# A change to a kernel

A Trainium2 kernel in raw Bass. Each change is traced through the code before it is run; then its result is given, and at the end why.

## The inputs

From the reference program:

~~~python
D_MODEL = 1024
BATCH = 1
SEQ = 256
DEPTH = 2
N_A_LAYERS = (DEPTH + 1) // 2
N_B_LAYERS = DEPTH // 2
N_DENSE = (DEPTH + 1) // 2
N_MOE = DEPTH // 2
MLA_HEADS = 8
QK_NOPE = 128
QK_ROPE = 64
V_HEAD = 128
Q_LORA = 384
KV_LORA = 256
ROPE_THETA = 10000.0
Q_BLOCK = 128
SWA_HEADS = 16
SWA_KV_HEADS = 2
SWA_HEAD_DIM = 64
WINDOW = 128
BLOCK = 128
REL_BUCKETS = 32
REL_MAX_DIST = 128
D_FF = 2816
N_EXPERTS = 8
TOP_K = 2
D_FF_EXPERT = 3584
EPS = 1e-6
NEG_INF = -1e30
kernel_name = "yoco_mla_swa_sink_t5_moe_trunk"
_drawn_inputs = setup_inputs
def setup_inputs(seed: int = 0) -> dict:
    key = jax.random.key(seed)
    ks = iter(jax.random.split(key, 40))
    f32 = jnp.float32
    def w(shape, fan_in):
        return jax.random.normal(next(ks), shape, f32) * (fan_in ** -0.5)
    def gain(shape):
        return 1.0 + 0.1 * jax.random.normal(next(ks), shape, f32)
    def small(shape, s=0.02):
        return s * jax.random.normal(next(ks), shape, f32)
    x = jax.random.normal(next(ks), (BATCH, SEQ, D_MODEL), f32)
    offset = jax.random.randint(next(ks), (BATCH, 1), 0, 1024, dtype=jnp.int32)
    positions = (offset + jnp.arange(SEQ, dtype=jnp.int32)[None, :]).astype(jnp.int32)
    kvw = SWA_KV_HEADS * SWA_HEAD_DIM
    return {
        "x": x,
        "positions": positions,
        "mla_w_in": w((N_A_LAYERS, D_MODEL, Q_LORA + KV_LORA + QK_ROPE), D_MODEL),
        "mla_g_q": gain((N_A_LAYERS, Q_LORA)),
        "mla_g_kv": gain((N_A_LAYERS, KV_LORA)),
        "mla_w_uq": w((N_A_LAYERS, Q_LORA, MLA_HEADS * (QK_NOPE + QK_ROPE)), Q_LORA),
        "mla_w_ukv": w((N_A_LAYERS, KV_LORA, MLA_HEADS * (QK_NOPE + V_HEAD)), KV_LORA),
        "mla_w_o": w((N_A_LAYERS, MLA_HEADS * V_HEAD, D_MODEL), MLA_HEADS * V_HEAD),
        "kv_g": gain((D_MODEL,)),
        "kv_w": w((D_MODEL, 2 * kvw), D_MODEL),
        "kv_b": small((2 * kvw,)),
        "swa_w_q": w((N_B_LAYERS, D_MODEL, SWA_HEADS * SWA_HEAD_DIM), D_MODEL),
        "swa_b_q": small((N_B_LAYERS, SWA_HEADS * SWA_HEAD_DIM)),
        "swa_sinks": small((N_B_LAYERS, SWA_HEADS), 0.5),
        "swa_w_o": w((N_B_LAYERS, SWA_HEADS * SWA_HEAD_DIM, D_MODEL), SWA_HEADS * SWA_HEAD_DIM),
        "swa_b_o": small((N_B_LAYERS, D_MODEL)),
        "rel_bias": small((REL_BUCKETS, SWA_HEADS), 0.5),
        "g_attn": gain((DEPTH, D_MODEL)),
        "g_ffn": gain((DEPTH, D_MODEL)),
        "ffn_w_gate": w((N_DENSE, D_MODEL, D_FF), D_MODEL),
        "ffn_w_up": w((N_DENSE, D_MODEL, D_FF), D_MODEL),
        "ffn_w_down": w((N_DENSE, D_FF, D_MODEL), D_FF),
        "moe_w_router": w((N_MOE, D_MODEL, N_EXPERTS), D_MODEL),
        "moe_w_gate": w((N_MOE, N_EXPERTS, D_MODEL, D_FF_EXPERT), D_MODEL),
        "moe_w_up": w((N_MOE, N_EXPERTS, D_MODEL, D_FF_EXPERT), D_MODEL),
        "moe_w_down": w((N_MOE, N_EXPERTS, D_FF_EXPERT, D_MODEL), D_FF_EXPERT),
        "g_final": gain((D_MODEL,)),
    }
def setup_inputs(seed=0):
    import zlib
    import numpy as np
    out = dict(_drawn_inputs(seed))
    spreads = {}
    factors = {'swa_b_q': 5.837, 'swa_sinks': 7.107}
    for name, (base, spread) in spreads.items():
        noise = np.random.default_rng([zlib.crc32(name.encode()), seed]).standard_normal(out[name].shape)
        drawn = base * np.exp(spread * noise) if base else spread * noise
        out[name] = __import__('jax').numpy.asarray(drawn.astype(out[name].dtype))
    for name, factor in factors.items():
        out[name] = (out[name] * factor).astype(out[name].dtype)
    return out
~~~

## The kernel

This version passes the check below. Parts that the changes do not touch are left out, as marked.

~~~python
from contextlib import ExitStack
import numpy as np
import concourse.bass as bass
from concourse import mybir
ALU = mybir.AluOpType
ACT = mybir.ActivationFunctionType
AX = mybir.AxisListType
F32 = mybir.dt.float32
F32R = mybir.dt.float32r
BF16 = mybir.dt.bfloat16
I32 = mybir.dt.int32
U32 = mybir.dt.uint32
P = 128
D = 1024
KD = D // P
S = 256
TT = S // P
# ... lines 18 to 31 left out
NE, DFE = 8, 3584
HALF_F = DFE // 2
CH = HALF_F // 4
TILES = HALF_F // P
GROUPS = ((0, 5), (5, 10), (10, TILES))
SLOTS = 96
NARROW = 64
REST = SLOTS - NARROW
SWEEPS = -(-S // SLOTS)
ITEMS_MAX = NE * SWEEPS
# ... lines 42 to 46 left out
FIRST_AT = 12
C_ID, C_TRI, C_ONE, C_MLA, C_WIN, C_IOTA = 0, 128, 256, 384, 768, 1024
C_E8 = C_IOTA + SLOTS
# ... lines 50 to 56 stand in the diff
MAGIC = 1.5 * 2.0 ** 23
TWO_PI = 2 * np.pi
C1 = float(np.float32(6.28125))
C2 = float(np.float32(np.round((TWO_PI - 6.28125) * 2 ** 20) / 2 ** 20))
C3 = float(np.float32(TWO_PI - 6.28125 - np.round((TWO_PI - 6.28125) * 2 ** 20) / 2 ** 20))
PI_LO = float(np.nextafter(np.float32(np.pi), np.float32(0)))
def constants():
    c = np.zeros((P, C_N), np.float32)
    r = np.arange(P)
    c[:, C_ID:C_ID + P] = np.eye(P)
    c[:, C_TRI:C_TRI + P] = r[:, None] < r[None, :]
    c[:, C_ONE:C_ONE + P] = 1.0
    causal = np.where(r[None, :] <= r[:, None], 0.0, NEG)
    c[:, C_MLA:C_MLA + P] = causal
    c[:, C_MLA + 2 * P:C_MLA + 3 * P] = causal
    c[:, C_WIN:C_WIN + P] = np.where(r[:, None] + P - r[None, :] < WINDOW, 0.0, NEG)
    c[:, C_WIN + P:C_WIN + 2 * P] = causal
    c[:, C_IOTA:C_IOTA + SLOTS] = np.arange(SLOTS)
    c[:, C_E8:C_E8 + NE] = np.arange(NE)
    exact = BUCKETS // 2
    log = [int(np.ceil(exact * 8.0 ** (j / 16) - 1e-9)) for j in range(1, BUCKETS - exact)]
    thr = [-1e9] + list(range(1, exact + 1)) + log
# ... lines 79 to 84 stand in the diff
        self.consts_loaded = sem("consts_loaded")
        self.x_loaded0 = sem("x_loaded0")
        self.x_loaded1 = sem("x_loaded1")
        self.smalls_loaded = sem("smalls_loaded")
        self.biasrows_loaded = sem("biasrows_loaded")
        self.rel_loaded = sem("rel_loaded")
# ... lines 91 to 103 left out
        self.ssq_ready = sem("ssq_ready")
        self.ms_ready = sem("ms_ready")
        self.rstd_ready = sem("rstd_ready")
        self.xn_ready = sem("xn_ready")
# ... lines 108 to 173 left out
        self.swo_mm = sem("swo_mm")
# ... lines 175 to 188 left out
        self.hh_ready = sem("hh_ready")
        self.tr_mm = sem("tr_mm")
        self.hhT_ready = sem("hhT_ready")
        self.down_mm = sem("down_mm")
# ... lines 193 to 198 stand in the diff
        self.xgT_ready_a = sem("xgT_ready_a")
        self.xgT_ready_v = sem("xgT_ready_v")
        self.selg_ready = sem("selg_ready")
# ... lines 202 to 204 left out
        self.h_added = sem("h_added")
def build(nc, x, positions, w_in, g_q, g_kv, w_uq, w_ukv, w_o, kv_g, kv_w, kv_b, swa_w_q, swa_b_q,
          swa_sinks, swa_w_o, swa_b_o, rel_bias, g_attn, g_ffn, f_gate, f_up, f_down, w_router,
          e_gate, e_up, e_down, g_final, consts, out):
    with ExitStack() as ctx:
        at = {}
        def sb(name, shape, dt=F32):
            t = ctx.enter_context(nc.sbuf_tensor(name, shape, dt))
            at[name] = nc.sbuf_base - 4 * int(np.prod(shape[1:]))
            return t
        def over(name, shape, under, columns):
            return nc.alloc_sbuf_tensor_at(name, shape, F32R, offset=at[under] + 4 * columns)
        ps = ctx.enter_context(nc.psum_tensor("ps", [P, 8, 512], F32))
        s = Semaphores(lambda name: ctx.enter_context(nc.semaphore(name)))
        slot_landed = [s.slot0, s.slot1, s.slot2, s.slot3, s.slot4, s.slot5, s.slot6]
        ring = sb("ring", [P, RING, SLOT])
        h = sb("h", [P, TT, D])
        xn = sb("xn", [P, TT, D])
        xT = sb("xT", [P, KD, S])
        xT2 = sb("xT2", [P, KD, S])
        arena = sb("arena", [P, 12288])
        cst = sb("cst", [P, C_N])
        vecs = sb("vecs", [V_N, P])
        vecT = sb("vecT", [P, V_N])
# ... lines 229 to 235 stand in the diff
        n_items = sb("n_items", [P, 2], I32)
        wide = sb("wide", [P, ITEMS_MAX], I32)
        order = sb("order", [P, NE], I32)
        place_of = sb("place_of", [P, 8, NE])
        place_of2 = sb("place_of2", [P, 8, NE])
        slots = sb("slots", [P, TT, ITEMS_MAX + 1])
        gates = sb("gates", [P, TT, ITEMS_MAX + 1])
        rt = sb("rt", [P, TT, 72])
        ridx = sb("ridx", [P, TT, 8], U32)
        ident = cst[:, C_ID:C_ID + P]
        def gcol(base, k):
            return vecT[:, base + k:base + k + 1]
        used = [0]
        def carve(n, pattern=None, **dims):
            v = arena[:, used[0]:used[0] + n]
            used[0] += n
            return v.rearrange(pattern, **dims) if pattern else v
        cq = carve(TT * QL, "p (t n) -> p t n", t=TT)
        ckv = carve(TT * KVL, "p (t n) -> p t n", t=TT)
        cqT = carve(3 * S, "p (k n) -> p k n", k=3)
        ckvT = carve(2 * S, "p (k n) -> p k n", k=2)
        qT = carve(MH * S, "p (k n) -> p k n", k=MH)
        qr = carve(TT * MH * ROPE, "p (t n) -> p t n", t=TT)
        qrT = carve(4 * S, "p (k n) -> p k n", k=4)
        krT = carve(S)
        kr = carve(TT * P, "p (t n) -> p t n", t=TT)
        probs = carve(MH * 3 * P, "p (k n) -> p k n", k=MH)
        pT = carve(2 * 3 * P, "p (k n) -> p k n", k=2)
        cosn = carve(TT * 2 * HALF, "p (t n) -> p t n", t=TT)
        ang = carve(6 * TT * HALF, "p (a t n) -> p a t n", a=6, t=TT)
        rtmp = carve(2 * MH * HALF, "p (a n) -> p a n", a=2)
        mstat = carve(MH * 8, "p (k n) -> p k n", k=MH)
        QK_BANK = (2, 3, 6, 7, 6, 7, 6, 7)
        kT = xn[:].rearrange("p t n -> p (t n)").rearrange("p (k n) -> p k n", k=MH)
        v_rows = xT[:].rearrange("p k n -> p (k n)").rearrange("p (t n) -> p t n", t=TT)
# ... lines 271 to 274 left out
        xT_hi = over("xT_hi", [P, KD, S], "xT", 0)
# ... lines 276 to 278 left out
        fhh = carve(2 * FC, "p (a n) -> p a n", a=2)
        fsg = carve(2 * FC, "p (a n) -> p a n", a=2)
        BIAS0 = used[0]
        bias0 = carve(AH * P, "p (k n) -> p k n", k=AH)
        bias1 = carve(AH * S, "p (k n) -> p k n", k=AH)
        onehot = sb("onehot", [P, 2, 3, P], BF16)
        assert used[0] <= 12288
        posq_i = sb("posq_i", [P, S], I32)
        posq = sb("posq", [P, S])
        posk_i = sb("posk_i", [P, 96], I32)
        posk = sb("posk", [P, 96])
        tabs_h = sb("tabs_h", [P, 2, 64])
        tabs = sb("tabs", [P, 64])
        tab_parts = sb("tab_parts", [P, 3, 64], BF16)
# ... lines 293 to 297 left out
        GATHER_BANK, DOWN_BANK = 4, 6
        Q_BANK = (0, 5, 5, 5)
        SCORE_BANK, SOUT_BANK = (2, 3, 4, 7), 6
        def head_at(n):
            return 4 * (n // 4) + (0, 2, 1, 3)[n % 4]
        sqT = carve(G * S, "p (k n) -> p k n", k=G)
# ... lines 304 to 310 stand in the diff
        soT = xT2
        bo_row = xn[:, 0, :]
        used[0] = 0
        sel = carve(TT * SLOTS, "p (t n) -> p t n", t=TT)
        selg = carve(TT * SLOTS, "p (t n) -> p t n", t=TT)
        sgt = carve(TT * P, "p (t n) -> p t n", t=TT)
        xgT = carve(KD * SLOTS, "p (k n) -> p k n", k=KD)
        hh = carve(HALF_F)
        sg = carve(2 * CH, "p (a n) -> p a n", a=2)
        hhT = carve(2 * TILES * SLOTS, "p (a j n) -> p a j n", a=2, j=TILES)
        ysb = carve(D)
        gfin = xT2[:].rearrange("p k n -> p (k n)")[:, 0:D]
# ... lines 323 to 450 left out
        def _(sp):
# ... lines 452 to 466 left out
            sp.dma_start(cst[:], consts).then_inc(s.consts_loaded, 16)
# ... lines 468 to 514 left out
            with sp.Fori(1, NE) as i:
                load_item(i, sp.value_load(order[0:1, bass.ds(i, 1)], min_val=0, max_val=NE - 1), False)
            items = sp.value_load(n_items[0:1, 0:1], min_val=NE, max_val=ITEMS_MAX)
            for sweep in range(1, SWEEPS):
                with sp.If(items > sweep * NE):
                    with sp.Fori(0, NE) as e:
                        load_item(e + sweep * NE, sp.value_load(order[0:1, bass.ds(e, 1)], min_val=0, max_val=NE - 1), False)
                with sp.Else():
                    sp.nop()
            sp.wait_ge(s.out_stored, 32)
        @block.gpsimd
        def _(pool):
# ... lines 527 to 533 stand in the diff
                more.append((posk_i[32 * kk:32 * kk + 32, 0:64], positions[0:1, 64 * kk:64 * kk + 64].to_broadcast([32, 64])))
                more.append((posk_i[32 * kk:32 * kk + 32, 64:96], positions[0:1, 32 * kk:32 * kk + 32].to_broadcast([32, 32])))
            done = [0]
            def rstd(dst, src, n=1):
                done[0] += 1
                pool.wait_ge(s.ms_ready, done[0])
                nc.gpsimd.tensor_tensor(stat[:, dst:dst + n], stat[:, src:src + n], cst[:, C_MH:C_MH + n], ALU.pow).then_inc(s.rstd_ready, 1)
# ... lines 541 to 551 left out
            for kk in range(4):
                c = slice(AH * kk, AH * kk + AH)
                pool.dma_start(tabs_h[32 * kk:32 * kk + 32, 0, c], rel_bias).then_inc(s.rel_loaded, 16)
                pool.dma_start(tabs_h[32 * kk + 1:32 * kk + 32, 1, c], rel_bias[0:31, :]).then_inc(s.rel_loaded, 16)
            rstd_rows()
# ... lines 557 to 567 stand in the diff
            pool.wait_ge(s.ahead_loaded, 32)
            pool.wait_ge(s.gu_read, 2)
            for n, m in enumerate(AHEAD):
# ... lines 571 to 573 left out
        def _(act):
            def squares(t):
                act.activation(xn[:, t, :], h[:, t, :], ACT.Square, accum_out=stat[:, t:t + 1]).then_inc(s.ssq_ready, 1)
            act.wait_ge(s.x_loaded0, 16)
            squares(0)
            act.wait_ge(s.x_loaded1, 16)
            squares(1)
            act.wait_ge(s.vecT_mm, 1)
            act.copy(vecT[:], ps[:, 0, 0:V_N]).then_inc(s.vecT_ready, 1)
# ... lines 583 to 585 left out
            for t in range(TT):
                act.wait_ge(s.latq_mm, t + 1)
                act.activation(cq[:, t, :], ps[:, 4 + t, 0:QL], ACT.Square, accum_out=stat[:, t:t + 1]).then_inc(s.ssq_ready, 1)
            for t in range(TT):
                act.wait_ge(s.latkv_mm, t + 1)
                act.activation(ckv[:, t, :], ps[:, 6 + t, 0:KVL], ACT.Square, accum_out=stat[:, 6 + t:7 + t]).then_inc(s.ssq_ready, 1)
            for u in range(8):
                if u == 2:
                    act.wait_ge(s.cT_mm, 2)
                    for k in range(2):
                        act.activation(ckvT[:, k, :], ps[:, 0, k * S:(k + 1) * S], ACT.Copy, scale=gcol(V_GKV, k)).then_inc(s.ckvT_ready, 1)
                    act.wait_ge(s.cT_mm, 3)
                    act.copy(krT, ps[:, 1, 0:S]).then_inc(s.krT_ready, 1)
                act.wait_ge(s.qk_mm, u + 1)
                dst = qT if u < 4 else kT
                act.copy(dst[:, 2 * (u % 4):2 * (u % 4) + 2, :], ps[:, QK_BANK[u], :].rearrange("p (k n) -> p k n", k=2)).then_inc(s.qk_ready, 1)
            for n in range(4):
                t, half = n // 2, n % 2
                act.wait_ge(s.ukv_v_mm, n + 1)
                act.copy(v_rows[:, t, half * 512:(half + 1) * 512], ps[:, n, :]).then_inc(s.v_ready, 1)
            for i in range(MH + 1):
                if i < MH:
                    act.wait_ge(s.negmax_ready, 2 * i + 2)
                    st = mstat[:, i, :]
                    act.activation(probs[:, i, 0:P], probs[:, i, 0:P], ACT.Exp, scale=MLA_SCALE, bias=st[:, 2:3],
                                   accum_out=st[:, 4:5]).then_inc(s.exp_ready, 1)
                    act.activation(probs[:, i, P:3 * P], probs[:, i, P:3 * P], ACT.Exp, scale=MLA_SCALE, bias=st[:, 3:4],
                                   accum_out=st[:, 5:6]).then_inc(s.exp_ready, 1)
                if i >= 1:
# ... lines 615 to 617 left out
                    act.copy(pT[:, (i - 1) % 2, :], ps[:, 4 + (i - 1) % 2, 0:3 * P]).then_inc(s.pT_ready, 1)
            def w_hi_part(q):
# ... lines 620 to 623 left out
                act.copy(hi, w).then_inc(s.whi_ready, 1)
            w_hi_part(0)
            w_hi_part(1)
            for t in range(TT):
                act.wait_ge(s.h_attn0, 2 * t + 2)
                squares(t)
                for b in range(2):
                    act.wait_ge(s.xg_ready, 2 * t + b + 1)
                    act.copy(xT_hi[:, 4 * b:4 * b + 4, t * P:(t + 1) * P], x_gained(t, b)).then_inc(s.xhi_ready, 1)
            for q in range(2, NU + 2):
# ... lines 634 to 643 left out
                for c, t in rows_T_of(q - 2):
# ... lines 645 to 647 left out
                    act.copy(hidden_T_place(fhhT_hi, c, t), hidden_T_bank(c, t)).then_inc(s.fhhT_hi_ready, 1)
# ... lines 649 to 652 left out
            act.activation(skT, ps[:, 4, 0:S], ACT.Identity, bias=gcol(V_KVB, 0)).then_inc(s.kT_ready, 1)
            for t in range(TT):
                act.wait_ge(s.sv_mm, t + 1)
                act.copy(sv[:, t, :], ps[:, 7 if t == 0 else 5, 0:P]).then_inc(s.sv_ready, 1)
            def sq_evac(u):
                act.wait_ge(s.sq_mm, u + 1)
                for j in range(2):
                    g = 2 * u + j
                    act.activation(sqT[:, g, :], ps[:, Q_BANK[u], j * S:(j + 1) * S], ACT.Identity, bias=gcol(V_BQ, g)).then_inc(s.sq_ready, 1)
            def sexp(i):
# ... lines 663 to 665 left out
                act.activation(bias0[:, i, :], bias0[:, i, :], ACT.Exp, bias=sstat[:, 1, 0, i:i + 1],
                               accum_out=sstat[:, 4, 0, i:i + 1]).then_inc(s.sexp_ready, 1)
                act.activation(bias1[:, i, :], bias1[:, i, :], ACT.Exp, bias=sstat[:, 1, 1, i:i + 1],
                               accum_out=sstat[:, 4, 1, i:i + 1]).then_inc(s.sexp_ready, 1)
            def spT_evac(n):
# ... lines 671 to 673 left out
                act.copy(spT[:, n % 4, :], ps[:, n % 2, 0:3 * P]).then_inc(s.spT_ready, 1)
            def swa_out(p):
                v = p % 2
                act.wait_ge(s.spv_mm, p + 1)
                act.copy(soT[:, 4 * v + p // 2, :], ps[:, SOUT_BANK, 0:S]).then_inc(s.soT_ready, 1)
# ... lines 679 to 705 left out
            spT_evac(14)
            spT_evac(15)
            swa_out(6)
# ... lines 709 to 715 stand in the diff
                c, a = n % 4, n % 2
                act.wait_ge(s.gu_mm, i * 8 + (n + 2))
                act.wait_ge(s.hh_ready, i * 8 + max(n - 1, 0) + 1)
# ... lines 719 to 723 left out
                act.activation(sg[64:SLOTS, a, :], ps[SLOTS:P, c, 0:CH], ACT.Silu).then_inc(s.sg_ready, 1)
            def hhT_evac(i, half, n, narrow):
                act.wait_ge(s.tr_mm, i * 6 + (3 * half + n + 2))
                m = NARROW if narrow else SLOTS
                j0, j1 = GROUPS[n]
                src = ps[:, T_BANK[half][n], 0:(j1 - j0) * SLOTS].rearrange("p (j n) -> p j n", j=j1 - j0)
                act.copy(hhT[:, half, j0:j1, 0:m], src[:, :, 0:m]).then_inc(s.hhT_ready, 1)
            act.sem_inc(s.sg_ready, 1)
# ... lines 732 to 741 stand in the diff
                act.wait_ge(s.sgt_mm, i + 2)
                act.copy(sgt[0:SLOTS].rearrange("p t n -> p (t n)"), ps[0:SLOTS, 7, 0:S]).then_inc(s.sgt_ready, 1)
                for half in range(2):
                    for c in range(4):
                        silu_part(i, 4 * half + c, narrow)
# ... lines 747 to 753 stand in the diff
                    return
                act.copy(ysb[NARROW:SLOTS, 512:1024], ps[SLOTS:P, DOWN_BANK, :]).then_inc(s.act_chain, 1)
                act.copy(ysb[0:SLOTS, 0:512], ps[0:SLOTS, DOWN_BANK, :]).then_inc(s.y_ready_a, 1)
            with act.Fori(0, items) as i:
                many = act.value_load(wide[0:1, bass.ds(i, 1)], min_val=0, max_val=1)
# ... lines 759 to 762 left out
            for t in range(TT):
                act.wait_ge(s.h_added, items * 4 + (2 * t + 3))
                act.activation(xT[:].rearrange("p k n -> p (k n)")[:, t * D:(t + 1) * D], h[:, t, :], ACT.Square,
                               accum_out=stat[:, t:t + 1]).then_inc(s.ssq_ready, 1)
            orow = out[0].rearrange("(t p) d -> t p d", p=P)
            for t in range(TT):
                act.wait_ge(s.xn_ready, 9 + t)
                act.dma_start(orow[t], xn[:, t, :]).then_inc(s.out_stored, 16)
        @block.tensor
        def _(pe):
            def rows_to_T(n, t, off):
                pe.wait_ge(s.xn_ready, 2 * n + t + 1)
                for k in range(KD):
                    mm = pe.transpose(ps[:, off + 2 * t + k // 4, (k % 4) * P:(k % 4 + 1) * P], xn[:, t, k * P:(k + 1) * P], ident)
# ... lines 777 to 779 left out
            pe.transpose(ps[:, 0, 0:V_N], vecs[:], ident[0:V_N, 0:V_N]).then_inc(s.vecT_mm, 1)
# ... lines 781 to 783 left out
            for name, bank, n, sem in (("win_q", 4, QL, s.latq_mm), ("win_kv", 6, KVL + ROPE, s.latkv_mm)):
                weights_here(pe, name)
                w = w_of(name)
                for t in range(TT):
                    pe.wait_ge(s.xT_ready, 2 * t + 2)
                    for k in range(KD):
                        mm = pe.matmul(ps[:, bank + t, 0:n], xT[:, k, t * P:(t + 1) * P], w[:, k, :],
# ... lines 791 to 952 left out
            def ffn_T(c, t):
# ... lines 954 to 957 left out
                bank = hidden_T_bank(c, t)
# ... lines 959 to 995 left out
            for t in range(TT):
# ... lines 997 to 1005 left out
                pe.matmul(ps[:, b, 0:P], cst[0:1, C_ONE:C_ONE + P], kvb_row[0:1, :], start=False, stop=True).then_inc(s.sv_mm, 1)
# ... lines 1007 to 1035 left out
            def sprobs_T(n):
# ... lines 1037 to 1042 left out
                pe.transpose(ps[:, n % 2, 2 * P:3 * P], bias1[:, i, P:2 * P], ident).then_inc(s.spT_mm, 1)
# ... lines 1044 to 1057 left out
            def swo_product(n, tiles, first, last):
# ... lines 1059 to 1063 left out
                if last:
                    mm.then_inc(s.swo_mm, 1)
# ... lines 1066 to 1107 left out
            swo_product(1, (2, 6), False, False)
            spv(7)
            swo_product(2, (2, 6), False, False)
# ... lines 1111 to 1116 stand in the diff
                    k = 4 * half + j
                    mm = pe.transpose(ps[:, HT_BANK[2 * t + half], j * P:(j + 1) * P], h[:, t, k * P:(k + 1) * P], ident)
                mm.then_inc(s.hT_mm, 1)
# ... lines 1120 to 1126 stand in the diff
            h_to_T(0, 0)
            h_to_T(0, 1)
            swo_product(3, range(4), True, False)
            h_to_T(1, 0)
            swo_product(3, range(4, KD), False, True)
# ... lines 1132 to 1139 stand in the diff
            pe.matmul(ps[:, 1, 0:8], tri, m0, start=True, stop=True)
            pe.matmul(ps[:, 1, 8:16], ones, m0, start=True, stop=False)
            pe.matmul(ps[:, 1, 8:16], tri, m1, start=False, stop=True).then_inc(s.route_cum_mm, 1)
            pe.matmul(ps[:, 3, 0:8], ones, m0, start=True, stop=False)
            pe.matmul(ps[:, 3, 0:8], ones, m1, start=False, stop=True).then_inc(s.route_cum_mm, 1)
            def gather():
                for k in range(KD):
                    for t in range(TT):
                        mm = pe.matmul(ps[:, GATHER_BANK + k // 4, (k % 4) * SLOTS:(k % 4 + 1) * SLOTS], xn[:, t, k * P:(k + 1) * P], sel[:, t, :],
# ... lines 1149 to 1152 left out
            def wide_step(bank, slots, left, right, first, last):
                thirds = [slots[:, 32 * j:32 * j + 32] for j in range(3)]
                for j in range(3):
                    pe.matmul(ps[32 * j:32 * j + 32, bank, :], thirds[j], left, start=first, stop=last)
                pe.matmul(ps[SLOTS:P, bank, :], thirds[2], right, start=first, stop=last)
                for j, cols in ((0, 0), (1, 0), (0, LASTQ), (1, LASTQ)):
                    q = 32 * j + cols // 4
                    mm = pe.matmul(ps[q:q + 32, bank + 1, 0:LASTQ], thirds[j], right[:, cols:cols + LASTQ], start=first, stop=last)
                return mm
            def wide_products(i, half, k, lhs, wg, wu):
# ... lines 1163 to 1169 left out
                def ups_of(c):
                    for j in range(3):
                        pe.matmul(ps[32 * j:32 * j + 32, c, 0:CH], thirds[j], wu[:, c * CH:(c + 1) * CH], start=first, stop=last)
                    mm = pe.matmul(ps[SLOTS:P, c, 0:CH], thirds[2], wg[:, c * CH:(c + 1) * CH], start=first, stop=last)
# ... lines 1174 to 1176 left out
                for c in (0, 2):
                    if first and half == 1:
                        pe.wait_ge(s.hh_ready, i * 8 + (c + 3))
# ... lines 1180 to 1183 left out
            def narrow_products(i, half, k, lhs, wg, wu):
                for c in range(4):
                    if k == 0 and half == 1:
                        pe.wait_ge(s.hh_ready, i * 8 + (c + 2))
# ... lines 1188 to 1193 left out
            def products(i, half, k, narrow):
# ... lines 1195 to 1197 left out
                if half == 0 and k == 0:
                    pe.wait_ge(s.xgT_ready_v, i + 2)
                if half == 0 and k == (4 if narrow else 0):
                    pe.wait_ge(s.xgT_ready_a, i + 2)
# ... lines 1202 to 1207 left out
            def scatter(i, t):
                if t == 0:
                    pe.wait_ge(s.y_ready_a, i + 1)
                    pe.wait_ge(s.y_ready_v, i + 1)
                    pe.wait_ge(s.sgt_ready, i + 1)
                for half in range(2):
                    j = 2 * t + half
                    if t == 1:
                        pe.wait_ge(s.h_added, i * 4 + (half + 2))
                    pe.matmul(ps[:, SCATTER_BANK[j], :], sgt[0:SLOTS, t, :], ysb[0:SLOTS, half * 512:(half + 1) * 512],
                              start=True, stop=True).then_inc(s.scat_mm, 1)
            def scatter_T(i):
                pe.wait_ge(s.selg_ready, i * 2 + 3)
                pe.wait_ge(s.h_added, i * 4 + 5)
                pe.transpose(ps[0:SLOTS, 7, 0:P], selg[:, 0, :], ident)
                pe.transpose(ps[0:SLOTS, 7, P:2 * P], selg[:, 1, :], ident).then_inc(s.sgt_mm, 1)
            def hidden_T(i, half, n, narrow):
                if n == 0:
                    pe.wait_ge(s.hh_ready, i * 8 + (4 * half + 5))
# ... lines 1227 to 1231 left out
                for j in range(j0, j1):
                    m = NARROW if narrow and j > j0 else SLOTS
                    c0 = (j - j0) * SLOTS
                    mm = pe.transpose(ps[:, T_BANK[half][n], c0:c0 + m], hh[0:m, :].rearrange("m (p j) -> m j p", j=TILES)[:, j, :], ident[0:m, 0:m])
                mm.then_inc(s.tr_mm, 1)
            def down(i, half, j, narrow):
# ... lines 1238 to 1247 left out
                if narrow:
                    lhs = hhT[:, half, j, 0:NARROW]
                    pe.matmul(ps[0:NARROW, DOWN_BANK, :], lhs, w[:, 0:512], start=first, stop=last)
                    mm = pe.matmul(ps[64:64 + NARROW, DOWN_BANK + 1, :], lhs, w[:, 512:1024], start=first, stop=last)
                else:
                    mm = wide_step(DOWN_BANK, hhT[:, half, j, :], w[:, 0:512], w[:, 512:1024], first, last)
                mm.then_inc(s.down_mm, 1)
# ... lines 1255 to 1260 stand in the diff
            def pe_item(i, narrow):
                for k in range(KD):
                    products(i, 0, k, narrow)
# ... lines 1264 to 1277 left out
                pe.wait_ge(s.sel_ready, i * 2 + 5)
# ... lines 1279 to 1281 left out
            with nc.Fori(0, items, engines=[mybir.EngineType.PE], hint_back_edge=True) as i:
                many = pe.value_load(wide[0:1, bass.ds(i, 1)], min_val=0, max_val=1)
# ... lines 1284 to 1290 left out
        def _(dve):
            chain = [0]
            def link(ins):
                chain[0] += 1
                ins.then_inc(s.dve_chain, 1)
                dve.wait_ge(s.dve_chain, chain[0])
            squares, norms = [0], [0]
            def mean_squares(dst, src, width, n=1, tiles=1):
                squares[0] += tiles
                norms[0] += 1
                dve.wait_ge(s.ssq_ready, squares[0])
                dve.tensor_scalar(stat[:, dst:dst + n], stat[:, src:src + n], 1.0 / width, EPS, ALU.mult, ALU.add).then_inc(s.ms_ready, 1)
            def norm_rows(t, gain=None):
                mean_squares(2 + t, t, D)
                dve.wait_ge(s.rstd_ready, norms[0])
                if gain is None:
                    dve.tensor_scalar(xn[:, t, :], h[:, t, :], stat[:, 4 + t:5 + t], None, ALU.mult).then_inc(s.xn_ready, 1)
                else:
                    dve.scalar_tensor_tensor(out=xn[:, t, :], in0=h[:, t, :], scalar=stat[:, 4 + t:5 + t], in1=gain,
                                             op0=ALU.mult, op1=ALU.mult).then_inc(s.xn_ready, 1)
# ... lines 1311 to 1343 left out
            for t in range(TT):
                dve.tensor_scalar(cq[:, t, :], ps[:, 4 + t, 0:QL], stat[:, 12 + t:13 + t], None, ALU.mult).then_inc(s.cq_ready, 1)
            mean_squares(10, 6, KVL, 2, 2)
            dve.wait_ge(s.cT_mm, 1)
            for k in range(3):
                dve.tensor_scalar(cqT[:, k, :], ps[:, k // 2, (k % 2) * S:(k % 2 + 1) * S], gcol(V_GQ, k), None, ALU.mult).then_inc(s.cqT_ready, 1)
            dve.wait_ge(s.rstd_ready, 4)
            for t in range(TT):
                dve.tensor_scalar(ckv[:, t, :], ps[:, 6 + t, 0:KVL], stat[:, 14 + t:15 + t], None, ALU.mult).then_inc(s.ckv_ready, 1)
# ... lines 1353 to 1365 left out
            for t in range(TT):
# ... lines 1367 to 1371 left out
                sin = cosn[:, t:t + 1, HALF:2 * HALF].to_broadcast([P, MH, HALF])
# ... lines 1373 to 1380 left out
                dve.tensor_tensor(o[:, :, HALF:ROPE], a, b, ALU.add).then_inc(s.qrope_ready, 1)
# ... lines 1382 to 1385 left out
            def mla_max(i):
                dve.wait_ge(s.score_mm, i + 1)
                st = mstat[:, i, :]
                dve.tensor_tensor(probs[:, i, :], ps[:, i % 4, 0:3 * P], cst[:, C_MLA:C_MLA + 3 * P], ALU.add).then_inc(s.s_ready, 1)
# ... lines 1390 to 1402 left out
            for i in range(MH + 3):
                if i < MH:
                    mla_max(i)
                if 1 <= i <= MH:
                    mla_norm(i - 1)
# ... lines 1408 to 1414 stand in the diff
            dve.wait_ge(s.rel_loaded, 16 * 8)
            by_h = [tabs_h[:, n, :].rearrange("p (k v g) -> p k v g", k=4, v=KVH) for n in range(2)]
            dve.tensor_tensor(tabs[:].rearrange("p (k g v) -> p k v g", k=4, v=KVH), by_h[0], by_h[1], ALU.subtract).then_inc(s.table_step, 1)
# ... lines 1418 to 1424 left out
            def add_out(n, mm, done, bank=(0, 1, 2, 3)):
# ... lines 1426 to 1428 left out
                dve.tensor_tensor(hv, hv, ps[:, bank[n], :], ALU.add).then_inc(done, 1)
# ... lines 1430 to 1436 left out
            def evac_xT_split(t):
                dve.wait_ge(s.xT_mm, 2 + t + 1)
                for b in range(2):
                    src = ps[:, 4 + 2 * t + b, :].rearrange("p (k n) -> p k n", k=4)
                    g = vecT[:, V_GF0 + 4 * b:V_GF0 + 4 * b + 4].unsqueeze(2).to_broadcast([P, 4, P])
# ... lines 1442 to 1463 left out
            def bias_out(r):
                dve.wait_ge(s.bias_mm, r + 1)
                for dst, c0, nj, m, n in ((bias1, 0, 2, C_WIN, S), (bias0, 128, 1, C_WIN + P, P)):
# ... lines 1467 to 1469 left out
                    dve.tensor_tensor(o, src, mask.unsqueeze(3).to_broadcast([P, nj, 4, AH]), ALU.add).then_inc(s.bias_ready, 1)
# ... lines 1471 to 1484 left out
            def ffn_add(n):
# ... lines 1486 to 1491 left out
                dve.tensor_tensor(hv, hv, ps[:, 5 + n % 2, :], ALU.add).then_inc(s.fh_added, 1)
# ... lines 1493 to 1517 left out
            evac_xT(2, 0, 0, xT, V_GA1)
            norm_rows(1)
            evac_xT(2, 1, 0, xT2, V_KVG)
            evac_xT(2, 1, 0, xT, V_GA1)
            def swa_scores(q):
                for i in range(4 * q, 4 * q + 4):
                    dve.wait_ge(s.sscore_mm, i + 1)
                    b = SCORE_BANK[i % 4]
                    dve.scalar_tensor_tensor(out=bias0[:, i, :], in0=ps[:, b, 0:P], scalar=SWA_SCALE, in1=bias0[:, i, :],
                                             op0=ALU.mult, op1=ALU.add).then_inc(s.ss_ready, 1)
                    dve.scalar_tensor_tensor(out=bias1[:, i, :], in0=ps[:, b, P:3 * P], scalar=SWA_SCALE, in1=bias1[:, i, :],
                                             op0=ALU.mult, op1=ALU.add).then_inc(s.ss_ready, 1)
# ... lines 1530 to 1533 left out
                sk = sinks[:, c].unsqueeze(1).to_broadcast([P, 2, 4])
# ... lines 1535 to 1537 left out
            def swa_norm(q):
# ... lines 1539 to 1541 left out
                link(dve.tensor_tensor(sstat[:, 6, :, c], sstat[:, 4, :, c], sstat[:, 3, :, c], ALU.add))
# ... lines 1543 to 1550 left out
            swa_norm(1)
            swa_scores(2)
            swa_scores(3)
# ... lines 1554 to 1586 stand in the diff
            link(dve.max_index(ridx[:, 1, :], top[:, 1, :], lg[:, 1, :]))
            link(dve.tensor_copy(idx, ridx[:]))
            dve.tensor_tensor(o1, e8, idx[:, :, 0:1].to_broadcast([P, TT, NE]), ALU.is_equal)
            link(dve.tensor_tensor(o2, e8, idx[:, :, 1:2].to_broadcast([P, TT, NE]), ALU.is_equal))
# ... lines 1591 to 1605 stand in the diff
            key, last_e, apart, moved = place_of[:, 0, :], place_of[:, 1, 0:2], place_of[:, 2, :], place_of[:, 4:8, :]
            link(dve.scalar_tensor_tensor(out=key, in0=counts, scalar=NARROW + 0.5, in1=e_row, op0=ALU.is_lt, op1=ALU.mult))
            link(dve.tensor_reduce(last_e[:, 0:1], key, AX.X, ALU.max))
            link(dve.tensor_scalar(last_e[:, 1:2], last_e[:, 0:1], 0.0, NE - 1.0, ALU.is_equal, ALU.mult))
            link(dve.tensor_tensor(last_e[:, 0:1], last_e[:, 0:1], last_e[:, 1:2], ALU.add))
            dve.tensor_scalar(key, e_row, NE - 1.5, None, ALU.is_ge)
            link(dve.tensor_scalar(apart, e_row, last_e[:, 0:1], None, ALU.is_equal))
            link(dve.tensor_tensor(apart, apart, key, ALU.subtract))
            def in_order(v, n):
                both = apart.unsqueeze(1).to_broadcast([P, n, NE])
                part, total = place_of2[:, 0:n, :], place_of2[:, 4:4 + n, 0:1]
                link(dve.tensor_tensor(part, v, both, ALU.mult))
                link(dve.tensor_reduce(total, part, AX.X, ALU.add))
                link(dve.tensor_tensor(part, both, total.to_broadcast([P, n, NE]), ALU.mult))
                link(dve.tensor_tensor(v, v, part, ALU.subtract))
            dve.tensor_copy(moved[:, 0:2, :], cum)
# ... lines 1622 to 1624 left out
            cum, counts = moved[:, 0:2, :], moved[:, 2, :]
            link(dve.tensor_copy(order[:], moved[:, 3, :]))
            for w in range(SWEEPS):
                link(dve.tensor_scalar(slots[:, :, w * NE:(w + 1) * NE], cum, -1.0 - w * SLOTS, None, ALU.add))
            top_count, more = rt[:, 0, 24:25], rt[:, 0, 25:25 + SWEEPS - 1]
            link(dve.tensor_reduce(top_count, counts, AX.X, ALU.max))
            for w in range(1, SWEEPS):
                link(dve.tensor_scalar(more[:, w - 1:w], top_count, w * SLOTS + 0.5, float(NE), ALU.is_ge, ALU.mult))
            link(dve.tensor_reduce(rt[:, 0, 28:29], more, AX.X, ALU.add))
            link(dve.tensor_scalar(n_items[:, 0:1], rt[:, 0, 28:29], float(NE), None, ALU.add))
            for w in range(SWEEPS):
                wide_w = dve.tensor_scalar(wide[:, w * NE:(w + 1) * NE], counts, w * SLOTS + NARROW + 0.5, None, ALU.is_ge)
# ... lines 1637 to 1641 left out
            link(dve.tensor_scalar(z[:, :, 2:3], z[:, :, 1:2], 1.0, None, ALU.add))
            link(dve.reciprocal(z[:, :, 3:4], z[:, :, 2:3]))
            link(dve.tensor_tensor(z[:, :, 4:5], z[:, :, 1:2], z[:, :, 3:4], ALU.mult))
            link(dve.tensor_tensor(g1, o1, z[:, :, 3:4].to_broadcast([P, TT, NE]), ALU.mult))
            link(dve.tensor_tensor(o2, o2, z[:, :, 4:5].to_broadcast([P, TT, NE]), ALU.mult))
            link(dve.tensor_tensor(g1, g1, o2, ALU.add))
            in_order(g1, TT)
            for w in range(SWEEPS):
                link(dve.tensor_copy(gates[:, :, w * NE:(w + 1) * NE], g1))
            iota = cst[:, C_IOTA:C_IOTA + SLOTS]
            items = dve.value_load(n_items[0:1, 0:1], min_val=NE, max_val=ITEMS_MAX)
            def add_rows(i, j):
# ... lines 1654 to 1656 left out
                dve.tensor_tensor(hv, hv, ps[:, SCATTER_BANK[j], :], ALU.add).then_inc(s.h_added, 1)
            def dve_item(i, narrow):
                for j in range(4):
                    add_rows(i, j)
                dve.wait_ge(s.sgt_mm, i + 1)
                for t in range(TT):
# ... lines 1663 to 1669 stand in the diff
                    dve.wait_ge(s.sg_ready, i * 16 + (2 * n + 3))
# ... lines 1671 to 1677 stand in the diff
                else:
                    dve.tensor_copy(ysb[0:NARROW, 512:768], ps[0:NARROW, DOWN_BANK + 1, 0:LASTQ]).then_inc(s.y_last, 1)
                    dve.tensor_copy(ysb[0:NARROW, 768:1024], ps[64:64 + NARROW, DOWN_BANK + 1, 0:LASTQ]).then_inc(s.y_ready_v, 1)
            with dve.Fori(0, items) as i:
                many = dve.value_load(wide[0:1, bass.ds(i, 1)], min_val=0, max_val=1)
                with dve.If(many > 0):
                    dve_item(i, False)
                with dve.Else():
# ... lines 1686 to 1692 stand in the diff
        "swa_w_q", "swa_b_q", "swa_sinks", "swa_w_o", "swa_b_o", "rel_bias", "g_attn", "g_ffn", "ffn_w_gate", "ffn_w_up",
        "ffn_w_down", "moe_w_router", "moe_w_gate", "moe_w_up", "moe_w_down", "g_final"]
def kernel(**inputs):
# ... lines 1696 to 1699 left out
    for name in _INS:
        a = np.ascontiguousarray(inputs[name])
# ... lines 1702 to 1704 left out
    args.append(nc.dram_tensor("consts", (P, C_N), F32, kind="ExternalInput").ap())
    args.append(nc.dram_tensor("out_0", (1, S, D), F32, kind="ExternalOutput").ap())
# ... lines 1707 to 1709 left out
~~~

## The check

Each version is built for the chip and then run in the instruction-level simulator with its race detector on. The run must end, and the outputs must be finite and agree with the reference within bounds. A version can fail by a data race, a semaphore race, a deadlock, NaN or inf, wrong values, a read of memory that it has not written, or a refusal by the build. The simulator fills memory that was never written with NaN and refuses most reads of bytes that still belong to an earlier tile. The race detector takes semaphore waits and drains, with what follows from them, as order. Queue order serves between TensorE's matmuls and transposes, except in the row-tile case below; on another engine it does not order a compute instruction's write after an earlier compute instruction's read, whatever the distance. It also counts as data races, when nothing orders them, two engines on one PSUM bank and 32-partition quadrant, reads included; two matmuls from different row tiles of one tiling mode into one bank and quadrant; and two Pool instructions in which different Q7 cores both read or both write the same 16 partitions, the cores being counted from each operand's start partition. A wait on an engine's compute instruction covers its earlier compute instructions. Most reads of SBUF or PSUM bytes last written under another tensor's name are refused, padding included.

## Change 1, to the kernel above

~~~diff
--- before.py
+++ after.py
@@ -50,7 +50,8 @@
 C_THR = C_E8 + NE
 C_INV = C_THR + 1
 C_MH = C_INV + HALF
-C_N = C_MH + TT
+C_NEXT = C_MH + TT
+C_N = C_NEXT + SLOTS
 V_GA0, V_GF0, V_GA1, V_KVG, V_GQ, V_GKV, V_KVB, V_BQ = 0, 8, 16, 24, 32, 35, 37, 38
 V_GF1 = V_BQ + G
 V_N = V_GF1 + KD
@@ -79,6 +80,7 @@
     c[:, C_THR] = np.tile(np.array(thr, np.float32), P // BUCKETS)
     c[:, C_INV:C_INV + HALF] = (10000.0 ** (-np.arange(HALF) / HALF)).astype(np.float32)
     c[:, C_MH:C_MH + TT] = -0.5
+    c[:, C_NEXT:C_NEXT + SLOTS] = np.arange(SLOTS) + 1
     return c
 class Semaphores:
     def __init__(self, sem):
@@ -193,6 +195,7 @@
         self.y_ready_a = sem("y_ready_a")
         self.y_ready_v = sem("y_ready_v")
         self.y_last = sem("y_last")
+        self.cleared = sem("cleared")
         self.sel_ready = sem("sel_ready")
         self.gath_mm = sem("gath_mm")
         self.gath_first = sem("gath_first")
@@ -229,7 +232,7 @@
         pos_i = sb("pos_i", [P, TT], I32)
         pos_f = sb("pos_f", [P, TT])
         stat = sb("stat", [P, 16])
-        wr = sb("wr", [P, KD, NE])
+        wr = sb("wr", [P, 2 * KD - 1, NE])
         kvb_row = sb("kvb_row", [1, P])
         sinks_h = sb("sinks_h", [P, AH])
         sinks = sb("sinks", [P, AH])
@@ -304,7 +307,6 @@
         skT = carve(S)
         sv = carve(TT * P, "p (t n) -> p t n", t=TT)
         spT = carve(4 * 3 * P, "p (k n) -> p k n", k=4)
-        grow = carve(D)
         assert used[0] <= BIAS0
         used[0] = BIAS0 + AH * 3 * P
         sstat = carve(8 * 2 * AH, "p (a b n) -> p a b n", a=8, b=2)
@@ -527,7 +529,7 @@
             more = [
                 (posq_i[:], positions[0:1, :].to_broadcast([P, S])),
                 (kvb_row[:], kv_b[P:2 * P].rearrange("(a n) -> a n", a=1)),
-                (wr[:], w_router[0].rearrange("(k p) e -> p k e", p=P)),
+                (wr[:, 0:KD, :], w_router[0].rearrange("(k p) e -> p k e", p=P)),
                 (sinks_h[:], swa_sinks[0:1, :].to_broadcast([P, AH])),
             ]
             for kk in range(4):
@@ -557,11 +559,15 @@
             rstd_rows()
             pool.wait_ge(s.sv_mm, 2)
             pool.dma_start(bo_row, swa_b_o[0:1, :].to_broadcast([P, D])).then_inc(s.rel_loaded, 16)
-            pool.dma_start(grow, g_ffn[1:2, :].to_broadcast([P, D])).then_inc(s.rel_loaded, 16)
-            pool.wait_ge(s.rel_loaded, 16 * 10)
+            pool.wait_ge(s.rel_loaded, 16 * 9)
             pool.wait_ge(s.xn_ready, 6)
             for t in range(TT):
                 nc.gpsimd.tensor_tensor(h[:, t, :], h[:, t, :], bo_row, ALU.add).then_inc(s.bo_added, 1)
+            pool.wait_ge(s.swo_mm, 2)
+            for v in (slots[:, :, ITEMS_MAX:ITEMS_MAX + 1], ):
+                nc.gpsimd.memset(v, -1.0).then_inc(s.cleared, 1)
+            for v in (gates[:, :, ITEMS_MAX:ITEMS_MAX + 1], ysb[:], sgt[:], hh[:]):
+                nc.gpsimd.memset(v, 0.0).then_inc(s.cleared, 1)
             rstd_rows()
             pool.wait_ge(s.swo_mm, 4)
             pool.dma_start(gfin, g_final.rearrange("(a n) -> a n", a=1).to_broadcast([P, D])).then_inc(s.rel_loaded, 16)
@@ -709,7 +715,9 @@
             swa_out(7)
             for t in range(TT):
                 act.wait_ge(s.h_attn1, 2 * t + 2)
-                squares(t)
+                act.activation(hhT[:].rearrange("p a j n -> p (a j n)")[:, 0:D], h[:, t, :], ACT.Square,
+                               accum_out=stat[:, t:t + 1]).then_inc(s.ssq_ready, 1)
+                act.copy(xn[:, t, :], h[:, t, :]).then_inc(s.xn_ready, 1)
             act.wait_ge(s.gate_arg, 1)
             act.activation(rt[:, :, 49:50], rt[:, :, 48:49], ACT.Exp).then_inc(s.gate_exp, 1)
             def silu_part(i, n, narrow):
@@ -732,10 +740,16 @@
             act.sem_inc(s.hhT_ready, 1)
             act.sem_inc(s.y_ready_a, 1)
             act.sem_inc(s.sgt_ready, 1)
+            def upper_xgT(n):
+                for j in range(4):
+                    ins = act.activation(xgT[:, 4 + j, :], ps[:, GATHER_BANK + 1, j * SLOTS:(j + 1) * SLOTS], ACT.Copy, scale=gcol(V_GF1, 4 + j))
+                ins.then_inc(s.xgT_ready_a, n)
             act.wait_ge(s.gath_first, 2)
-            act.copy(xgT[:, 0:4, :].rearrange("p k n -> p (k n)"), ps[:, GATHER_BANK, 0:4 * SLOTS]).then_inc(s.xgT_ready_v, 1)
+            for j in range(4):
+                ins = act.activation(xgT[:, j, :], ps[:, GATHER_BANK, j * SLOTS:(j + 1) * SLOTS], ACT.Copy, scale=gcol(V_GF1, j))
+            ins.then_inc(s.xgT_ready_v, 1)
             act.wait_ge(s.gath_mm, 2)
-            act.copy(xgT[:, 4:8, :].rearrange("p k n -> p (k n)"), ps[:, GATHER_BANK + 1, 0:4 * SLOTS]).then_inc(s.xgT_ready_a, 2)
+            upper_xgT(2)
             act.wait_ge(s.counts_ready, 1)
             items = act.value_load(n_items[0:1, 0:1], min_val=NE, max_val=ITEMS_MAX)
             def act_item(i, narrow):
@@ -747,7 +761,7 @@
                     for n in range(3):
                         hhT_evac(i, half, n, narrow)
                 act.wait_ge(s.gath_mm, i + 3)
-                act.copy(xgT[:, 4:8, :].rearrange("p k n -> p (k n)"), ps[:, GATHER_BANK + 1, 0:4 * SLOTS]).then_inc(s.xgT_ready_a, 1)
+                upper_xgT(1)
                 act.wait_ge(s.down_mm, i * (2 * TILES) + (2 * TILES + 1))
                 if narrow:
                     act.copy(ysb[0:NARROW, 0:512], ps[0:NARROW, DOWN_BANK, :]).then_inc(s.y_ready_a, 1)
@@ -1111,6 +1125,8 @@
             pe.wait_ge(s.soT_ready, 8)
             swo_product(0, (3, 7), False, True)
             swo_product(1, (3, 7), False, True)
+            def keep_busy(bank, n):
+                pe.matmul(ps[:, bank, 0:n], ident, cst[:, 0:n], start=True, stop=True)
             def h_to_T(t, half):
                 pe.wait_ge(s.h_attn1, 2 * t + half + 1)
                 for j in range(4):
@@ -1120,7 +1136,8 @@
             def router(t, half):
                 pe.wait_ge(s.hT_ready, 2 * t + half + 1)
                 for k in range(4 * half, 4 * half + 4):
-                    mm = pe.matmul(ps[:, 2, t * NE:(t + 1) * NE], xT[:, k, t * P:(t + 1) * P], wr[:, k, :], start=(k == 0), stop=(k == KD - 1))
+                    mm = pe.matmul(ps[:, 2, t * KD * NE:(t + 1) * KD * NE], xT[:, k, t * P:(t + 1) * P],
+                                   wr[:, k:k + KD, :].rearrange("p k n -> p (k n)"), start=(k == 0), stop=(k == KD - 1))
                 if half == 1:
                     mm.then_inc(s.router_mm, 1)
             swo_product(2, (3, 7), False, True)
@@ -1132,8 +1149,11 @@
             router(0, 0)
             router(0, 1)
             router(1, 0)
+            keep_busy(5, 256)
             h_to_T(1, 1)
             router(1, 1)
+            keep_busy(7, 512)
+            keep_busy(7, 384)
             pe.wait_ge(s.route_mask, 1)
             tri, ones = cst[:, C_TRI:C_TRI + P], cst[:, C_ONE:C_ONE + P]
             m0, m1 = rt[:, 0, 8:16], rt[:, 1, 8:16]
@@ -1255,6 +1275,7 @@
             for q in (s.gu_mm, s.gu_read, s.tr_mm, s.down_mm, s.gath_mm, s.gath_first, s.sgt_mm, s.scat_mm):
                 pe.sem_inc(q, 1)
             pe.wait_ge(s.sel_ready, 3)
+            pe.wait_ge(s.xn_ready, 8)
             gather()
             pe.wait_ge(s.counts_ready, 1)
             items = pe.value_load(n_items[0:1, 0:1], min_val=NE, max_val=ITEMS_MAX)
@@ -1408,7 +1429,8 @@
                 if i >= 3:
                     mla_out(i - 3)
             dve.wait_ge(s.biasrows_loaded, 16 * 12)
-            link(dve.tensor_tensor(wr[:], wr[:], vecT[:, V_GF1:V_GF1 + KD].unsqueeze(2).to_broadcast([P, KD, NE]), ALU.mult))
+            dve.memset(wr[:, KD:2 * KD - 1, :], 0.0).then_inc(s.y_last, 1)
+            link(dve.tensor_tensor(wr[:, 0:KD, :], wr[:, 0:KD, :], vecT[:, V_GF1:V_GF1 + KD].unsqueeze(2).to_broadcast([P, KD, NE]), ALU.mult))
             link(dve.tensor_copy(posq[:], posq_i[:]))
             link(dve.tensor_copy(posk[:], posk_i[:]))
             link(dve.tensor_scalar(posk[:], posk[:], cst[:, C_THR:C_THR + 1], None, ALU.add))
@@ -1554,33 +1576,28 @@
             swa_norm(2)
             swa_norm(3)
             dve.wait_ge(s.bo_added, 2)
-            dve.wait_ge(s.rel_loaded, 16 * 10)
             def evac_hT(t, half):
                 dve.wait_ge(s.hT_mm, 2 * t + half + 1)
                 src = ps[:, HT_BANK[2 * t + half], :].rearrange("p (k n) -> p k n", k=4)
                 dve.tensor_copy(xT[:, 4 * half:4 * half + 4, t * P:(t + 1) * P], src).then_inc(s.hT_ready, 1)
             add_out(0, s.swo_mm, s.h_attn1, SWO_BANK)
             add_out(1, s.swo_mm, s.h_attn1, SWO_BANK)
-            norm_rows(0, grow)
             add_out(2, s.swo_mm, s.h_attn1, SWO_BANK)
             evac_hT(0, 0)
             evac_hT(0, 1)
+            mean_squares(2, 0, D)
             evac_hT(1, 0)
-            dve.memset(ysb[:], 0.0).then_inc(s.y_last, 1)
-            dve.memset(sgt[:], 0.0).then_inc(s.y_last, 1)
-            dve.memset(hh[:], 0.0).then_inc(s.y_last, 1)
-            dve.memset(slots[:, :, ITEMS_MAX:ITEMS_MAX + 1], -1.0).then_inc(s.y_last, 1)
-            dve.memset(gates[:, :, ITEMS_MAX:ITEMS_MAX + 1], 0.0).then_inc(s.y_last, 1)
-            for q in (s.sel_ready, s.selg_ready, s.hh_ready, s.y_ready_v, s.xgT_ready_v, s.h_added):
-                dve.sem_inc(q, 1)
             add_out(3, s.swo_mm, s.h_attn1, SWO_BANK)
             evac_hT(1, 1)
             mean_squares(3, 1, D)
+            dve.wait_ge(s.cleared, 5)
+            for q in (s.sel_ready, s.selg_ready, s.hh_ready, s.y_ready_v, s.xgT_ready_v, s.h_added):
+                dve.sem_inc(q, 1)
             lg, mask, top, idx = (rt[:, :, 8 * n:8 * n + 8] for n in range(4))
             o1, o2, z, g1 = (rt[:, :, 8 * n:8 * n + 8] for n in range(4, 8))
             e8 = cst[:, C_E8:C_E8 + NE].unsqueeze(1).to_broadcast([P, TT, NE])
             dve.wait_ge(s.router_mm, 2)
-            link(dve.tensor_copy(lg, ps[:, 2, 0:TT * NE].rearrange("p (t n) -> p t n", t=TT)))
+            link(dve.tensor_copy(lg, ps[:, 2, 0:TT * KD * NE].rearrange("p (t k n) -> p t k n", t=TT, k=KD)[:, :, 0, :]))
             dve.max(top[:, 0, :], lg[:, 0, :])
             link(dve.max(top[:, 1, :], lg[:, 1, :]))
             dve.max_index(ridx[:, 0, :], top[:, 0, :], lg[:, 0, :])
@@ -1591,15 +1608,13 @@
             dve.tensor_tensor(mask, o1, o2, ALU.add).then_inc(s.route_mask, 1)
             link(dve.tensor_tensor(z[:, :, 0:1], top[:, :, 1:2], top[:, :, 0:1], ALU.subtract))
             dve.wait_ge(s.rstd_ready, norms[0])
-            dve.scalar_tensor_tensor(out=xn[:, 1, :], in0=h[:, 1, :], scalar=stat[:, 5:6], in1=grow,
-                                     op0=ALU.mult, op1=ALU.mult).then_inc(s.xn_ready, 1)
             dve.tensor_tensor(z[:, :, 0:1], z[:, :, 0:1], stat[:, 4:6].unsqueeze(2), ALU.mult).then_inc(s.gate_arg, 1)
             dve.wait_ge(s.route_cum_mm, 1)
             cum = rt[:, :, 64:72]
             link(dve.scalar_tensor_tensor(out=cum, in0=ps[:, 1, 0:TT * NE].rearrange("p (t n) -> p t n", t=TT), scalar=1.0, in1=mask,
                                           op0=ALU.add, op1=ALU.mult))
             for t in range(TT):
-                dve.tensor_scalar(sel[:, t, :], cst[:, C_IOTA:C_IOTA + SLOTS], 1.0, cum[:, t, 0:1], ALU.add, ALU.is_equal).then_inc(s.sel_ready, 1)
+                dve.tensor_scalar(sel[:, t, :], cst[:, C_NEXT:C_NEXT + SLOTS], cum[:, t, 0:1], stat[:, 4 + t:5 + t], ALU.is_equal, ALU.mult).then_inc(s.sel_ready, 1)
             dve.wait_ge(s.route_cum_mm, 2)
             e_row = cst[:, C_E8:C_E8 + NE]
             counts = ps[:, 3, 0:8]
@@ -1663,7 +1678,7 @@
                     dve.tensor_scalar(selg[:, t, :], iota, slots[:, t, bass.ds(i, 1)], gates[:, t, bass.ds(i, 1)], ALU.is_equal, ALU.mult).then_inc(s.selg_ready, 1)
                 dve.wait_ge(s.gath_mm, i + 2)
                 for t in range(TT):
-                    dve.tensor_scalar(sel[:, t, :], iota, slots[:, t, bass.ds(i + 1, 1)], None, ALU.is_equal).then_inc(s.sel_ready, 1)
+                    dve.tensor_scalar(sel[:, t, :], iota, slots[:, t, bass.ds(i + 1, 1)], stat[:, 4 + t:5 + t], ALU.is_equal, ALU.mult).then_inc(s.sel_ready, 1)
                 for n in range(8):
                     half, c, a = n // 4, n % 4, n % 2
                     m = NARROW if narrow else SLOTS
@@ -1671,7 +1686,8 @@
                     dve.wait_ge(s.tr_mm, i * 6 + (3 * half + 1))
                     dve.tensor_tensor(hh[0:m, c * CH:(c + 1) * CH], sg[0:m, a, :], ps[0:m, c, 0:CH], ALU.mult).then_inc(s.hh_ready, 1)
                 dve.wait_ge(s.gath_first, i + 3)
-                dve.tensor_copy(xgT[:, 0:4, :].rearrange("p k n -> p (k n)"), ps[:, GATHER_BANK, 0:4 * SLOTS]).then_inc(s.xgT_ready_v, 1)
+                dve.tensor_tensor(xgT[:, 0:4, :], ps[:, GATHER_BANK, 0:4 * SLOTS].rearrange("p (k n) -> p k n", k=4),
+                                  vecT[:, V_GF1:V_GF1 + 4].unsqueeze(2).to_broadcast([P, 4, SLOTS]), ALU.mult).then_inc(s.xgT_ready_v, 1)
                 dve.wait_ge(s.down_mm, i * (2 * TILES) + (2 * TILES + 1))
                 if narrow:
                     dve.tensor_copy(ysb[0:NARROW, 512:1024], ps[64:64 + NARROW, DOWN_BANK + 1, :]).then_inc(s.y_ready_v, 1)
@@ -1686,7 +1702,7 @@
                     dve_item(i, True)
             for j in range(4):
                 add_rows(items, j)
-            dve.wait_ge(s.rel_loaded, 16 * 11)
+            dve.wait_ge(s.rel_loaded, 16 * 10)
             for t in range(TT):
                 norm_rows(t, gfin)
 _INS = ["x", "positions", "mla_w_in", "mla_g_q", "mla_g_kv", "mla_w_uq", "mla_w_ukv", "mla_w_o", "kv_g", "kv_w", "kv_b",
~~~

### Trace

1. Hunks in order.
- Constants: `C_NEXT`, 96 new columns of `cst` holding 1..96.
- New semaphore `cleared`.
- `wr` grows to [P, 15, 8]; its DMA fills `wr[:, 0:KD, :]`.
- `grow` (arena carve, DMA on `rel_loaded`) removed; Pool wait 16*10 becomes 16*9.
- Pool: after `swo_mm >= 2`, five memsets (`slots`, `gates`, `ysb`, `sgt`, `hh`) on `cleared`.
- ACT: layer-1 Square output goes to `hhT` flat [0:1024] for both t; new copy `h` to `xn` on `xn_ready`.
- ACT: `xgT` evacuations become scaled activations from banks 4 and 5.
- PE: `keep_busy` matmuls into banks 5 and 7; router output 64 columns per t in bank 2; wait `xn_ready >= 8` before `gather()`.
- DVE: memset of `wr[:, 8:15]` on `y_last`; `norm_rows(0, grow)`, the second `xn` write and five memsets removed; `mean_squares(2, 0, D)`; wait `cleared >= 5`; strided `lg` read; `sel` scaled by `stat[:, 4+t]`; scaled `xgT` evacuation; final wait 16*10.

2. Counts. `rel_loaded`: 8 table DMAs, `bo_row`, `gfin` give 160; the waits 144 (Pool) and 160 (DVE) are full counts, and `gfin` is issued by Pool after its own wait for 144. The dropped DVE wait guarded `grow` only. `xn_ready`: 6 before this phase, two ACT copies give 8, the final `norm_rows` give 9 and 10, matching `9 + t`. `ssq_ready` and `ms_ready`: `norm_rows(0, grow)` held one `mean_squares(2, 0, D)`, which is retained, so `squares` and `norms` are unchanged. `y_last` falls from 5 to 1 before the loop; no wait on it is printed, and any is in lines left out.

3. Arithmetic. Router: column j of the window for step k is `wr[k + j]`; j = 0 sums `xT[k]` times `wr[k]` over k = 0..7, which `[:, :, 0, :]` selects (columns 0:8 and 64:72). k = 7 reads rows 7..14, inside 15 rows; rows 8..14 come from the memset, which the following `link` wait covers on DVE and which precedes `hT_ready`. The t = 1 group starts only after `router(0, 1)` has finished its group, so the cleared bits leave the data intact. Gather: `xn` = h, `sel` = match times rstd of the token, gain applied per feature partition with `gcol(V_GF1, k)`: the same product as before. `iota + 1 == cum` equals `C_NEXT == cum`. `stat[:, 4:6]` is read after `dve.wait_ge(s.rstd_ready, norms[0])`. The values agree.

4. Arena offsets. Layer-2 views: `sel` 0:192, `selg` 192:384, `sgt` 384:640, `xgT` 640:1408, `hh` 1408:3200, `sg` 3200:4096, `hhT` 4096:6784, `ysb` 6784:7808. Attention views: the reset of `used` before `sqT` is left out; from a reset to 0, `sqT` is 0:2048, `skT` 2048:2304, `sv` 2304:2560, `spT` 2560:4096, and `bias0`, `bias1` lie at or above `BIAS0`. `ysb`, `hh`, `sgt` and `hhT` therefore alias attention buffers.

5. Do the Pool memsets come after the last attention use? `swo_mm >= 2` comes from `swo_product(1, (3, 7), False, True)`, after `pe.wait_ge(s.soT_ready, 8)`. That increment follows `swa_out(7)` waiting on `spv_mm >= 8`, behind all PE reads of `sqT`, `skT`, `sv`, `spT` and the bias transposes; the ACT copy covers the earlier exponentials and `spT` copies, and the DVE bias writes feed those transposes. The overwrite is ordered. The memsets are writes to disjoint bytes, and memsets do not read. Two consecutive Pool instructions over all 128 partitions use the same core for the same partitions, so the cross-core rule is not met. Readers: `dve.wait_ge(s.cleared, 5)` precedes the `sem_inc` group and all later DVE signals; 5 needs every increment. Pool reaches the memsets without needing DVE, and `rstd_rows()` follows, so no cycle forms.

6. The ACT copy into `xn`. `bo_row = xn[:, 0, :]` is read by the Pool adds; `dve.wait_ge(s.bo_added, 2)` precedes `add_out`, whose `h_attn1` ACT waits on. The copy reads `h` after `h_attn1 >= 2t + 2`. PE reads `xn` after `xn_ready >= 8`. The next writers of `h` are the `add_rows`, behind PE signals that follow that wait. Closed.

7. The Square outputs. Before the change `squares(t)` wrote `xn[:, t, :]`, disjoint per t. Now both trips write `hhT` flat [0:D], arena 4096:5120, with no t in the index:
- t = 0: wait `h_attn1 >= 2`, Square writes 4096:5120, `ssq_ready` +1, copy to `xn[:, 0]`.
- t = 1: wait `h_attn1 >= 4`, Square writes 4096:5120 again.
Does `h_attn1 >= 4` follow the first Square? DVE order: `add_out(2)`, `evac_hT(0, 0)`, `evac_hT(0, 1)`, `mean_squares(2, 0, D)`, `evac_hT(1, 0)`, `add_out(3)`. `mean_squares` holds `dve.wait_ge(s.ssq_ready, squares[0])`, whose count is the t = 0 Square, and it stands before `add_out(3)`, which gives the fourth increment. The second write is ordered through that chain. The next `hhT` writer, `hhT_evac`, follows `gate_arg`, which follows `mean_squares(3, 1, D)`. Against the bias region, `h_attn1 >= 2` follows `swo_mm`, as in step 5.

8. `keep_busy(5, 256)`. Operands fp32 in SBUF, output in one bank. Bank 5 was evacuated by `sq_evac`, which the score matmuls consumed long before. Whether `SWO_BANK` or `HT_BANK` contains 5 or 7 is left out. `SOUT_BANK` is 6 and the router uses 2. At this point PE has waited `hT_ready >= 3`, which covers `add_out(0..2)` and three evacuations. Still open is the bank of `swo_product(3)`, read by `add_out(3)`; if it were 5, the product would be overwritten. The printed lines do not give it.

9. `keep_busy(7, ...)`. It follows `hT_ready >= 4`, covering every `add_out` and `evac_hT`. Concurrent readers: DVE on bank 2 (`lg`), a different bank. Next use of bank 7 is `scatter(0, 0)`, in PE queue order and full row tile. `add_rows(0, j)` reads `SCATTER_BANK` behind waits left out; junk in banks 5 and 7 is finite and `gather()` rewrites bank 5 columns 0:384. Whether the first trip adds a bank before a scatter has filled it depends on lines left out.

10. Scaled evacuations. ACT reads bank 4 after `gath_first >= 2` and bank 5 after `gath_mm`, with the waits unchanged; the increment on the last of four activations covers the earlier three. The four outputs are disjoint. The DVE `tensor_tensor` has one PSUM input and one SBUF input, which the Trainium skill, "PSUM — Partial Sum Buffer", allows; it warns only against two PSUM inputs. `vecT` is long written. The two pointer scalars in the `sel` instructions are both fp32.

11. Moved `sem_inc` group. It now follows `add_out(3)` and `mean_squares(3, 1, D)`; nothing before it needs its counts. `sel[:, t, :]` at 0:192 is written after `router_mm`, behind attention.

12. Weighing. No printed line yields a fault. The riskiest printed access is the repeated Square write into `hhT`, closed by the `ssq_ready` wait in `mean_squares(2, 0, D)` standing before `add_out(3)`. Unresolved items include the bank tables for `keep_busy(5, 256)` and any `y_last` wait, both unprinted. The version is expected to pass.

Verdict before the run: it passes the check (chance of passing: 66 in 100).

### Result

The version passed the check. It also gave the right result on a Trainium2 chip.

## Why change 1 passed

A near version read memory that it had not written, or went out of bounds:

~~~text
RuntimeError: Attempt to read data for sbuf tensor wr (id: 18) accessed memory that's partially uninitialized
~~~

From that version to this one:

~~~diff
--- before.py
+++ after.py
@@ -1430,4 +1430,5 @@
                     mla_out(i - 3)
             dve.wait_ge(s.biasrows_loaded, 16 * 12)
+            dve.memset(wr[:, KD:2 * KD - 1, :], 0.0).then_inc(s.y_last, 1)
             link(dve.tensor_tensor(wr[:, 0:KD, :], wr[:, 0:KD, :], vecT[:, V_GF1:V_GF1 + KD].unsqueeze(2).to_broadcast([P, KD, NE]), ALU.mult))
             link(dve.tensor_copy(posq[:], posq_i[:]))
~~~

The most exposed place is the widened router operand `wr[:, k:k + KD, :]`. `wr` now has 15 rows, and the DMA and the gain multiply touch `wr[:, 0:KD, :]` only. Step k reads rows k..k+7, so k = 1 already reaches row 8 and k = 7 reads rows 7..14.

The line `dve.memset(wr[:, KD:2 * KD - 1, :], 0.0)` writes those 7 rows, 56 elements per partition. The `link` wait on the next DVE instruction covers it, since under the check a wait on an engine's compute instruction covers its earlier compute instructions. The later `hT_ready` increments carry that order to `router`.

The near version lacks only this line, and its message says that a read of `wr` met partially uninitialized memory. The message names no instruction; the reader is likely the router matmul. The deciding rule comes from the check and the message: every byte a matmul operand reads must have been written, even if the result is discarded. The old code read `wr[:, k, :]`, always a loaded row.

Rows 8..14 feed only output columns that `[:, :, 0, :]` skips, so the logits likely would not change on a chip without the memset (not run).

The trace in hindsight. Step 3 closed the real risk: rows 8..14 of `wr` come from the memset, ordered by `link` and `hT_ready`. Step 12 ranked the repeated Square write into `hhT` above it.

Step 5 is false in "Pool reaches the memsets without needing DVE": `pool.wait_ge(s.xn_ready, 6)` waits on DVE's `norm_rows`. No cycle forms because that work precedes `dve.wait_ge(s.cleared, 5)`.

Step 4 guessed the reset of `used`, and the bias remark in step 7 leans on that layout. Steps 8 and 9 rested on unprinted bank tables and PE order. The result settles, for this run, the doubts on `keep_busy(5, 256)`, the first `add_rows` trip and any `y_last` wait.

To carry over. When a matmul operand is widened into a sliding window over a grown tile, list the rows read at the last k and find a writer, ordered before the matmul, for each row that the load does not fill. This holds even when the extra output columns are never read.
